# A change to a kernel

A Trainium2 kernel in raw Bass. Each change is traced through the code before it is run; then its result is given, and at the end why.

## The inputs

From the reference program:

~~~python
D_MODEL = 1024
BATCH = 1
SEQ = 256
DEPTH = 2
D_FF = 2816
NORM_EPS = 1e-6
HY_WIDTH = D_MODEL // 4
HY_ORDER = 2
HY_SHORT = 3
HY_BANDS = 16
HY_EMB = 1 + 2 * HY_BANDS
HY_FILTER_HIDDEN = 64
HY_FAST_DECAY_PCT = 0.3
HY_SLOW_DECAY_PCT = 1.5
HY_DECAY_TARGET = 1e-2
HY_DECAY_SHIFT = 0.0
HY_IN = (HY_ORDER + 1) * HY_WIDTH
MLA_HEADS = 4
MLA_QK_NOPE = 128
MLA_QK_ROPE = 64
MLA_V_HEAD = 128
MLA_Q_LORA = D_MODEL // 4
MLA_KV_LORA = D_MODEL // 8
MLA_WIDTH = MLA_HEADS * MLA_V_HEAD
ROPE_BASE = 10000.0
Q_BLOCK = 128
GLA_HEADS = 4
GLA_WIDTH = D_MODEL // 4
GLA_KEY = GLA_WIDTH // 2
GLA_DK = GLA_KEY // GLA_HEADS
GLA_DV = GLA_WIDTH // GLA_HEADS
GLA_GATE_RANK = 16
GLA_GATE_NORM = 16.0
GLA_CHUNK = 64
MIX_WIDTH = HY_WIDTH + MLA_WIDTH + GLA_WIDTH
IN_SPLITS = (HY_IN, MLA_Q_LORA, MLA_KV_LORA, MLA_QK_ROPE, GLA_KEY, GLA_KEY, GLA_WIDTH, GLA_GATE_RANK, GLA_GATE_RANK, GLA_WIDTH)
IN_WIDTH = sum(IN_SPLITS)
kernel_name = 'hybrid_hyena_mla_gla_macaron_encoder'
~~~

The reference program's inputs, by name, type and shape:

~~~text
x: float32 [1, 256, 1024]
ffn1_norm: float32 [2, 1024]
ffn1_w_gate: float32 [2, 1024, 2816]
ffn1_w_up: float32 [2, 1024, 2816]
ffn1_w_down: float32 [2, 2816, 1024]
mix_norm: float32 [2, 1024]
w_in: float32 [2, 1024, 2016]
hy_conv_w: float32 [2, 3, 768]
hy_conv_b: float32 [2, 768]
hy_filt_w1: float32 [2, 33, 64]
hy_filt_b1: float32 [2, 64]
hy_filt_freq1: float32 [2, 64]
hy_filt_w2: float32 [2, 64, 64]
hy_filt_b2: float32 [2, 64]
hy_filt_freq2: float32 [2, 64]
hy_filt_w3: float32 [2, 64, 1024]
hy_skip: float32 [2, 2, 256]
hy_out_norm: float32 [2, 256]
mla_q_norm: float32 [2, 256]
mla_w_uq: float32 [2, 256, 768]
mla_kv_norm: float32 [2, 128]
mla_w_ukv: float32 [2, 128, 1024]
mla_out_norm: float32 [2, 512]
gla_w_gate_fwd: float32 [2, 16, 128]
gla_b_gate_fwd: float32 [2, 128]
gla_w_gate_bwd: float32 [2, 16, 128]
gla_b_gate_bwd: float32 [2, 128]
gla_head_norm: float32 [2, 64]
w_out: float32 [2, 1024, 1024]
ffn2_norm: float32 [2, 1024]
ffn2_w_gate: float32 [2, 1024, 2816]
ffn2_w_up: float32 [2, 1024, 2816]
ffn2_w_down: float32 [2, 2816, 1024]
final_norm: float32 [1024]
~~~

## The kernel

This version passes the check below. Parts that the changes do not touch are left out, as marked.

~~~python
from contextlib import ExitStack
import math
import numpy as np
import concourse.bass as bass
from concourse import mybir
F32 = mybir.dt.float32
F32R = mybir.dt.float32r
U8 = mybir.dt.uint8
ACT = mybir.ActivationFunctionType
ALU = mybir.AluOpType
AX = mybir.AxisListType
P = 128
SEQ, D, FF, DEPTH = 256, 1024, 2816, 2
T = SEQ // P
KD = D // P
CH = FF // 256
RING = 3
# ... lines 18 to 22 left out
SLOTS = FFN2 + FFN_SLOTS
# ... lines 24 to 30 left out
MLA_SCALE = float(DN + DR) ** -0.5
# ... lines 32 to 46 left out
TURNS = 4
# ... lines 48 to 50 left out
        self.sem, self.per = sem, per
    def at(self, l, v=1):
        return l * self.per + v
def pos(n):
    return (n + 1) % RING
def build(nc, x_d, w_d, par_d, cst_d, fil_d, gate_d, dft_d, rope_d, mask_d, fin_d, out_d):
    with ExitStack() as ctx:
        def sb(name, shape, dt=F32):
            return ctx.enter_context(nc.sbuf_tensor(name, shape, dt))
        def mark(name, per):
            return Mark(ctx.enter_context(nc.semaphore(name)), per)
        raw = [sb(f"w_raw{i}", [P, 4, 512]) for i in range(RING)]
        WH = [sb(f"w_high{i}", [P, 4, 512], F32R) for i in range(RING)]
        WL = [sb(f"w_low{i}", [P, 4, 512], F32R) for i in range(RING)]
        x = sb("x", [P, T, D])
        xn = sb("x_normed", [P, T, D])
        XB = sb("xT_split", [P, KD, 2, SEQ], F32R)
        XH, XL = XB[:, :, 0, :], XB[:, :, 1, :]
# ... lines 69 to 78 left out
        par = sb("par", [P, NPAR])
# ... lines 80 to 114 left out
        G = view(4, SEQ)
# ... lines 116 to 122 left out
        part, both = NV[:, 0], NV[:, 1]
        XG = [v.rearrange("p a b -> p (a b)") for v in (Y, TT)]
        fil = scratch[:, 0:NFIL]
        at = NFIL
        H1, H2 = view(SEQ, at=at), view(SEQ, at=at + SEQ)
        ARG, TURN = view(SEQ, at=at + 2 * SEQ), view(SEQ, at=at + 3 * SEQ)
        HW = view(2, T, 512, at=at + 4 * SEQ)
        HS = view(T, 512, at=at + 4 * SEQ + 2048)
        HD = view(T, 512, at=at + 4 * SEQ + 3072)
        assert at + 4 * SEQ + 4096 <= filter_cols
        PS = ctx.enter_context(nc.psum_tensor("psum", [P, 8, 512], F32))
        s_in0, s_in1, s_cst, s_par0, s_par1, s_in = (mark(n, 0) for n in (
            "x_first_half", "x_second_half", "identity_landed", "params_landed", "next_params_landed", "constants_landed"))
        landed = [mark(f"slot_landed{i}", SLOTS // RING * 16) for i in range(RING)]
        quarter = [mark(f"first_quarter{i}", 0) for i in range(8)]
        s_qh, s_ql, s_col = mark("quarter_high", 0), mark("quarter_low", 0), mark("spare_column", 0)
        s_hi, s_lo, s_used = mark("slot_high", SLOTS), mark("slot_low", SLOTS), mark("slot_used", SLOTS)
        s_par, s_mask, s_kz = mark("params_copied", 1), mark("masks_made", 0), mark("k_rope_zeros", 0)
        s_fil1, s_fil = mark("filter_mlp_landed", 16), mark("filter_pack_landed", 48)
        s_x = mark("x_updated", 4 * NORMS)
# ... lines 143 to 149 stand in the diff
        f_rd = mark("filter_mm_read", 2)
        f_mm, f_arg, f_sin = mark("filter_mm", 2), mark("sine_argument", 2), mark("sine", 2)
        f_w3, f_hw, f_hs = mark("filter_taps", 4), mark("taps_windowed", 4), mark("taps_summed", 1)
        k_mm, k_oc, k_ev = mark("filter_dft", 4), mark("filter_odd_copied", 2), mark("filter_spectrum", 2)
        c_base, c_conv, c_tr, c_nat = mark("conv_centre", 6), mark("conv_done", 6), mark("conv_turned", 3), mark("conv_natural", 3)
        g_qk, g_in, g_z, g_az = mark("gla_qk", 1), mark("gate_in", 1), mark("gate_mm", 1), mark("gate_logits", 1)
        g_ln, g_g0 = mark("gate_log", 1), mark("gate_exponents", 1)
        g_e, g_lq, g_gu = mark("level_exp", LEVELS), mark("level_qk", LEVELS), mark("level_exponents", LEVELS - 1)
        g_ls, g_la = mark("level_scores", LEVELS + 1), mark("level_scores_kept", LEVELS + 1)
        g_vr = mark("gla_vr", 2)
        g_o, g_sq, g_s8, g_r8, g_y, g_r = (mark(n, 1) for n in ("gla_out", "gla_squares", "gla_sums", "gla_rstd", "gla_y", "gla_silu"))
        q_ss, q_r, q_n, q_kt, q_kr = (mark(n, 1) for n in ("latent_squares", "latent_rstd", "latent_normed", "k_rope_products", "k_rope"))
        q_tr, q_hi, q_lo, q_krt = mark("latent_turned", 2), mark("latent_high", 2), mark("latent_low", 2), mark("k_rope_turned_copied", 1)
        a_qn, a_qt, a_qr, a_qtr, a_qre = mark("q_copied", 2), mark("q_rope_products", 1), mark("q_rope", 1), mark("q_rope_turned", 1), mark("q_rope_copied", 1)
        a_km, a_vm, a_kn, a_v = mark("first_keys", 1), mark("values", 1), mark("k_copied", 2), mark("v_copied", 2)
        a_s, a_mx, a_p, a_pt, a_pte = (mark(n, 2) for n in ("scores", "score_max", "probs", "probs_turned", "probs_turned_copied"))
        a_o, a_oe = mark("attended", 2), mark("attended_scaled", 2)
        a_sq, a_r, a_y = mark("mla_squares", 2), mark("mla_rstd", 1), mark("mla_y", 1)
        h_oc, h_pr, h_y, h_inv, h_z = (mark(n, 2) for n in ("hy_odd_copied", "hy_parts_joined", "hy_spectrum", "hy_inverse", "hy_gated"))
        h_u = mark("hy_dft", 4)
        h_sq, h_r, h_yy = mark("hy_squares", 2), mark("hy_rstd", 1), mark("hy_y", 1)
        s_step = {n: mark(f"step_{n}", 0) for n in ("pe", "pool", "dve")}
        chain = {n: mark(f"order_{n}", LINKS[n]) for n in LINKS}
# ... lines 173 to 192 left out
        def halves(v):
            return v.rearrange("p (t m) -> p t m", t=T)
        def in_order(v):
            return halves(v)
# ... lines 197 to 200 left out
        def _(e):
# ... lines 202 to 204 left out
            def stream(first, last):
                with e.Fori(first, last) as i:
                    for u in range(RING):
                        e.wait_ge(s_lo.sem, (i - 1) * RING + u + 1)
                        fetch(i * RING + u, pos(u))
            def half_x(n, m):
                c = slice(n * 512, (n + 1) * 512)
# ... lines 212 to 229 left out
            for i, (t, n) in enumerate(((0, 0), (0, 1), (1, 0))):
                e.wait_ge(s_y.sem, i + 1)
                c = slice(n * 512, (n + 1) * 512)
# ... lines 233 to 235 left out
        def _(e):
# ... lines 237 to 240 left out
            def rstd(l, m, v, src, dst, inv, n, done):
                e.wait_ge(m.sem, m.at(l, v))
                a, b = st[:, src:src + n], st[:, dst:dst + n]
                link(l, e.tensor_tensor(b, a, cst[:, inv:inv + n], ALU.mult))
# ... lines 245 to 250 left out
                    for n in range(2):
                        e.wait_ge(s_ss.sem, s_ss.at(l, 4 * j + parts(j).index((t, n)) + 1))
                        s = st[:, T_SS + 2 * t + n:T_SS + 2 * t + n + 1]
                        if n == 0:
                            link(ll, e.tensor_tensor(r, s, cst[:, I_D:I_D + 1], ALU.add))
                        else:
                            link(ll, e.tensor_tensor(r, r, s, ALU.add))
                    e.tensor_tensor(r, r, cst[:, I_POW:I_POW + 1], ALU.pow).then_inc(s_rstd.sem, 1)
            def levels(l, b):
                B = 1 << b
                e.wait_ge(g_e.sem, g_e.at(l, b + 1))
                g = [G[:, n, :].rearrange("p (a w b) -> p a w b", w=2, b=B) for n in range(4)]
                n = SEQ // (2 * B)
                sb_, pf, sf, pb_ = g
                def add(to, side, of, oside, i, last=False):
                    o = of[:, :, oside, i:i + 1].to_broadcast([P, n, B])
                    return e.tensor_tensor(to[:, :, side, :], to[:, :, side, :], o, ALU.add)
                link(l, add(sf, 0, pf, 1, B - 1))
                link(l, add(pb_, 1, sb_, 0, 0))
# ... lines 270 to 276 stand in the diff
                e.dma_start(wg[64:96, :, :].rearrange("p a b -> p (a b)"), gate_d[bass.ds(l, 1), :, :].rearrange("s p n -> (s p) n")).then_inc(s_fil.sem, 16)
                x_rstd(l, 0)
                x_rstd(l, 1)
                for o in range(2):
                    for p in range(T):
                        e.wait_ge(f_hw.sem, f_hw.at(l, o * 2 + p + 1))
                        a, b = HW[:, o, p, 0:256], HW[:, o, p, 256:512]
                        link(l, e.tensor_tensor(HS[:, p, o * 256:(o + 1) * 256], a, b, ALU.add))
                        link(l, e.tensor_tensor(HD[:, p, o * 256:(o + 1) * 256], a, b, ALU.subtract))
                e.tensor_tensor(HS[0:1, 0, :], HS[0:1, 0, :], fil[0:1, F_SKIP:F_SKIP + 512], ALU.add).then_inc(f_hs.sem, 1)
                rstd(l, q_ss, 1, T_S4, T_R4, I_CQ, 4, q_r)
                e.wait_ge(q_kt.sem, q_kt.at(l))
                e.tensor_tensor(xn[:, :, 640:704], KT[:, 0], KT[:, 1], ALU.add).then_inc(q_kr.sem, 1)
                levels(l, 0)
                levels(l, 1)
                levels(l, 2)
                levels(l, 3)
                levels(l, 4)
                levels(l, 5)
                rstd(l, h_sq, 2, T_SH, T_RH, I_H, 2, h_r)
                levels(l, 6)
                rstd(l, a_sq, 2, T_SM, T_RM, I_M, 2, a_r)
# ... lines 299 to 305 stand in the diff
        @block.scalar
        def _(e):
            link = linker(e, "act")
            e.dma_start(cst[:], cst_d).then_inc(s_cst.sem, 16)
            e.dma_start(par[:], par_d[:, 0:NPAR]).then_inc(s_par0.sem, 16)
            e.dma_start(par_next[:].rearrange("p a b -> p (a b)"), par_d[:, NPAR:]).then_inc(s_par1.sem, 16)
            def hi(l, n, occ=None):
                p, k = (pos(n), n // RING + 1) if occ is None else occ
                e.wait_ge(landed[p].sem, l * landed[p].per + k * 16)
                e.wait_ge(s_used.sem, l * SLOTS + n + 1)
                e.activation(filled(WH[p], n), filled(raw[p], n), ACT.Copy).then_inc(s_hi.sem, 1)
            def hi_part(n, q):
                e.wait_ge(quarter[4 * n + q].sem, 16)
                e.activation(WH[pos(n)][:, q, :], raw[pos(n)][:, q, :], ACT.Copy).then_inc((s_qh if q < 3 else s_hi).sem, 1)
            def squares(l, j):
                for i, (t, n) in enumerate(parts(j)):
                    c = T_SS + 2 * t + n
                    if l == 0 and j == 0:
                        e.wait_ge((s_in0, s_in1)[n].sem, 16)
                    else:
                        e.wait_ge(s_x.sem, s_x.at(l, 4 * j + 1 + i))
                    e.activation(xn[:, t, n * 512:(n + 1) * 512], x[:, t, n * 512:(n + 1) * 512], ACT.Square,
                                 accum_out=st[:, c:c + 1]).then_inc(s_ss.sem, 1)
# ... lines 329 to 336 stand in the diff
                for g in range(4):
                    turned_high(l, turn, g, g, (2 * g, 2 * g + 1), col)
                hi(l, slot + 1)
            def turned(l, j, turn, col, slot):
                e.wait_ge(s_par.sem, s_par.at(l))
                for g in range(4):
                    turned_high(l, turn, g, X_BANKS[g], (2 * g, 2 * g + 1), col)
                    if l == 0 and slot == 0:
                        hi_part(0, g)
                if l == 0 and slot == 0:
                    for q in range(4):
                        hi_part(1, q)
                else:
                    hi(l, slot + 1)
                squares(l, j)
            def rstd_row(l, f):
                e.wait_ge(s_rm.sem, s_rm.at(l, f + 1))
                e.activation(row, PS[:, 0, 0:SEQ], ACT.Copy, scale=float(D) ** 0.5).then_inc(s_rc.sem, 1)
            def part_copy(l, q, f, slot):
                e.wait_ge(s_used.sem, used(l, slot))
                e.activation(part, PS[:, 4 + 2 * f:6 + 2 * f, SEQ:2 * SEQ], ACT.Copy).then_inc(s_part.sem, 1)
# ... lines 358 to 360 left out
            def ht_high(l, q, f, pr):
                e.wait_ge(s_h.sem, s_h.at(l, 2 * q + f + 1))
                e.activation(HHB[pr][:, f, :], hid[:, f, :], ACT.Copy).then_inc(s_hh.sem, 1)
# ... lines 364 to 366 left out
            def ffn(l, f, base, j, turn, col):
                if f:
                    hi(l, base)
                turned(l, j, turn, col, base)
# ... lines 371 to 376 left out
                def chunk(c, pr):
                    q = f * CH + (c - 1)
                    for h in range(2):
                        if c is not first:
                            part_copy(l, q, h, base + 3 * c - 4 + h)
                        silu(l, q, h)
                        if c is first and h == 0:
                            part_copy(l, q, 1, base + 1)
                        if c is not first:
# ... lines 386 to 388 left out
                first = 1
                chunk(first, 1)
# ... lines 391 to 404 left out
            def copy(dst, src, m=None, **kw):
                r = e.activation(dst, src, ACT.Copy, **kw)
                if m is not None:
                    r.then_inc(m.sem, 1)
            def conv_centre(tile, bank, dst):
                e.activation(C[:, dst, :], PS[:, bank, 0:SEQ], ACT.Identity, scale=par[:, C_W1 + tile:C_W1 + tile + 1],
                             bias=par[:, C_CB + tile:C_CB + tile + 1]).then_inc(c_base.sem, 1)
            def natural(l, n, which, bank):
                e.wait_ge(c_tr.sem, c_tr.at(l, n))
                copy(NV[:, which].rearrange("p a b -> p (a b)"), PS[:, bank, :], c_nat)
# ... lines 415 to 417 left out
            def spectrum_odd(l, o, bank):
                e.wait_ge(h_u.sem, h_u.at(l, 2 * o + 1))
                copy(ODD[:, 0], PS[:, bank, :], h_oc)
            def level_exp(l, b):
# ... lines 422 to 427 left out
                for n in range(2):
                    first = G[:, 2 * n:2 * n + 1, 0:1]
                    src = bass.AP(first.tensor, first.offset, [first.ap[0], [2 * B, SEQ // (2 * B)], [SEQ + B, 2], [1, B]])
# ... lines 431 to 433 left out
            def blocks_keep(l, b, bank):
                B = 1 << b
                e.wait_ge(g_ls.sem, g_ls.at(l, b + 2))
                for i in range(P // B):
                    rows_, c = slice(i * B, (i + 1) * B), (i ^ 1) * B
                    r = e.activation(AD[rows_, :, :, c:c + B], PS[rows_, bank:bank + 4, 0:256].rearrange("p h (t c) -> p h t c", t=T)[:, :, :, c:c + B], ACT.Copy)
                r.then_inc(g_la.sem, 1)
            def probs(l, s):
# ... lines 442 to 444 left out
                for h in range(H):
                    c = T_MX + 4 * s + h
                    r = e.activation(PE_[:, h, :], PS[:, 4 + 2 * s + h // 2, (h % 2) * SEQ:(h % 2 + 1) * SEQ], ACT.Exp,
                                     scale=MLA_SCALE, bias=st[:, c:c + 1], accum_out=st[:, T_RS + 4 * s + h:T_RS + 4 * s + h + 1])
# ... lines 449 to 455 left out
            for l in range(DEPTH):
                linked["act"] = 0
                e.activation(st[:, NST:NST + 1], st[:, NST:NST + 1], ACT.Copy)
# ... lines 459 to 482 left out
                copy(QK[:, 0, :], PS[:, 2, 0:SEQ], scale=GDK ** -0.5)
# ... lines 484 to 487 left out
                for n in range(2):
                    r = e.activation(HH[:, n, :], PS[:, 5, n * SEQ:(n + 1) * SEQ], ACT.Copy, scale=par[:, C_QN + n:C_QN + n + 1])
# ... lines 490 to 494 left out
                copy(KVH[:], PS[:, 6, 0:SEQ], q_hi, scale=par[:, C_KVN:C_KVN + 1])
# ... lines 496 to 498 left out
                link(l, e.activation(Z[:, 1], Z[:, 1], ACT.Exp, scale=-1.0))
# ... lines 500 to 545 left out
                for t in range(T):
                    v = xn[:, t, 0:256]
                    r = e.activation(v, v, ACT.Copy, scale=st[:, T_RH + t:T_RH + t + 1])
                r.then_inc(h_yy.sem, 1)
                probs_turned(l, 1)
                turned_high(l, 2, 0, Y_BANKS[0], Y_TILES[0], C_GO, by_parity)
# ... lines 552 to 558 left out
                turned_high(l, 2, 1, Y_BANKS[1], Y_TILES[1], C_GO)
                turned_high(l, 2, 2, Y_BANKS[2], Y_TILES[2], C_GO)
# ... lines 561 to 564 left out
                turned_high(l, 2, 3, Y_BANKS[3], Y_TILES[3], C_GO)
                ffn(l, 1, FFN2, 2, 3, C_G2)
                if l < DEPTH - 1:
                    hi(l, SLOTS)
            squares(DEPTH, 0)
            c = slice(512, 1024)
            e.wait_ge(s_rstd.sem, s_rstd.at(DEPTH, 2))
            e.wait_ge(s_xg.sem, 4)
            e.activation(xn[:, 1, c], XG[1][:, c], ACT.Copy, scale=rstd_col(0, 1)).then_inc(s_ya.sem, 1)
            e.wait_ge(s_ya.sem, 1)
            e.dma_start(out_d[P:2 * P, c], xn[:, 1, c]).then_inc(s_out.sem, 16)
        @block.vector
        def _(e):
            link = linker(e, "dve")
            gain = C.rearrange("p a b -> p (a b)")
            def lo(l, n, p=None):
                p = pos(n) if p is None else p
                e.wait_ge(s_hi.sem, s_hi.at(l, n + 1))
                e.tensor_tensor(filled(WL[p], n), filled(raw[p], n), filled(WH[p], n).bitcast(F32), ALU.subtract).then_inc(s_lo.sem, 1)
            def lo_part(n, q):
                e.wait_ge(*((s_qh.sem, 3 * n + q + 1) if q < 3 else (s_hi.sem, n + 1)))
# ... lines 586 to 596 stand in the diff
            def norm_low(l, turn, col, banks=range(4)):
                for g in range(4):
                    turned_low(l, turn, g, banks[g], (2 * g, 2 * g + 1), col)
            def add_parts(l, q, f):
                e.wait_ge(s_part.sem, s_part.at(l, 2 * q + f + 1))
                e.tensor_tensor(both, PS[:, 4 + 2 * f:6 + 2 * f, 0:SEQ], part, ALU.add).then_inc(s_both.sem, 1)
            def gate_normed(l, q, f):
                e.wait_ge(s_both.sem, s_both.at(l, 2 * q + f + 1))
                e.tensor_tensor(hid[:, f, :], both[:, 0, :], row, ALU.mult).then_inc(s_gn.sem, 1)
            def gate(l, q, f, pr):
                e.wait_ge(s_silu.sem, s_silu.at(l, 2 * q + f + 1))
                e.scalar_tensor_tensor(out=hid[:, f, :], in0=both[:, 1, :], scalar=0.5 * float(D) ** 0.5, in1=sg[:, f, :],
                                       op0=ALU.mult, op1=ALU.mult).then_inc(s_h.sem, 1)
            def ht_low(l, q, f, pr):
                e.wait_ge(s_hh.sem, s_hh.at(l, 2 * q + f + 1))
                e.tensor_tensor(HLB[pr][:, f, :], hid[:, f, :], HHB[pr][:, f, :].bitcast(F32), ALU.subtract).then_inc(s_hl.sem, 1)
            def update(l, slot, j):
                for i, (t, n) in enumerate(parts(j + 1)):
                    if t * n:
# ... lines 616 to 621 left out
                    e.scalar_tensor_tensor(out=xs, in0=PS[:, t * 2 + n, :], scalar=1.0 if j == 1 else rstd_col(j, t), in1=xs,
                                           op0=ALU.mult, op1=ALU.add).then_inc(s_x.sem, 1)
                    if l == DEPTH - 1 and j == 2:
                        c = slice(n * 512, (n + 1) * 512)
                        e.wait_ge(s_gain.sem, 1)
                        e.wait_ge(s_x.sem, s_x.at(l, 4 * j + 4 + i + 1))
                        e.tensor_tensor(XG[t][:, c], x[:, t, c], gain[:, c], ALU.mult).then_inc(s_xg.sem, 1)
            def argument(l, n, bank, b, f):
                e.wait_ge(f_mm.sem, f_mm.at(l, n + 1))
                a, t = ARG[0:HYF], TURN[0:HYF]
                e.tensor_scalar(a, PS[0:HYF, bank, 0:SEQ], par[0:HYF, b:b + 1], par[0:HYF, f:f + 1], ALU.add, ALU.mult).then_inc(f_rd.sem, 1)
                e.wait_ge(f_rd.sem, f_rd.at(l, n + 1))
                link(l, e.tensor_scalar(t, a, 1 / (2 * math.pi), ROUND, ALU.mult, ALU.add))
                link(l, e.tensor_scalar(t, t, -ROUND, None, ALU.add))
                for c in (TWO_PI_A, TWO_PI_B, TWO_PI_C):
                    link(l, e.scalar_tensor_tensor(out=a, in0=t, scalar=-c, in1=a, op0=ALU.mult, op1=ALU.add))
                e.tensor_scalar(a, a, PI_F, -PI_F, ALU.min, ALU.max).then_inc(f_arg.sem, 1)
            def ffn(l, f, base, j, turn, col):
                if l == 0 and f == 0:
                    for g in range(4):
                        turned_low(l, turn, g, X_BANKS[g], (2 * g, 2 * g + 1), col)
# ... lines 643 to 645 left out
                else:
                    norm_low(l, turn, col, X_BANKS)
# ... lines 648 to 653 left out
                def chunk(c, pr):
                    q = f * CH + (c - 1)
                    for h in range(2):
                        if c is not first:
# ... lines 658 to 660 left out
                        if c is not first:
# ... lines 662 to 666 left out
                    if f == 0 and c is first:
                        argument(l, 1, 3, C_FB2, C_FF2)
                    lo(l, base + 3 * c + 1, pos(base + 1))
                first = 1
                e.wait_ge(s_rc.sem, s_rc.at(l, f + 1))
                chunk(first, 1)
# ... lines 673 to 690 left out
                else:
                    e.wait_ge(s_in.sem, 16 * (N_IN + 1))
                    e.tensor_scalar(gain, gain, float(D) ** 0.5, None, ALU.mult).then_inc(s_gain.sem, 1)
                update(l, base + FFN_SLOTS - 1, 2 * f)
            def taps(l, n, tile, bank, dst):
                e.wait_ge(c_base.sem, c_base.at(l, n))
                link(l, e.scalar_tensor_tensor(out=C[:, dst, 1:SEQ], in0=PS[:, bank, 0:SEQ - 1], scalar=par[:, C_W0 + tile:C_W0 + tile + 1],
                                               in1=C[:, dst, 1:SEQ], op0=ALU.mult, op1=ALU.add))
                e.scalar_tensor_tensor(out=C[:, dst, 0:SEQ - 1], in0=PS[:, bank, 1:SEQ], scalar=par[:, C_W2 + tile:C_W2 + tile + 1],
                                       in1=C[:, dst, 0:SEQ - 1], op0=ALU.mult, op1=ALU.add).then_inc(c_conv.sem, 1)
            def level_qk(l, b):
# ... lines 702 to 704 left out
                e.tensor_tensor(QKL[b % 4], QK, sg[:], ALU.mult).then_inc(g_lq.sem, 1)
            def level_keep(l, b, bank=0):
# ... lines 707 to 712 left out
                e.copy_predicated(AD, m, PS[:, bank:bank + 4, 0:256].rearrange("p h (t c) -> p h t c", t=T)).then_inc(g_la.sem, 1)
            def score_max(l, s):
# ... lines 715 to 717 left out
                e.tensor_scalar(st[:, c:c + 4], st[:, c:c + 4], -MLA_SCALE, None, ALU.mult).then_inc(a_mx.sem, 1)
            def attended(l, s):
# ... lines 720 to 724 left out
                e.tensor_tensor(xn[:, s, 256:768].rearrange("p (h d) -> p h d", h=H), PS[:, 4 + 2 * s, :].rearrange("p (h d) -> p h d", h=H),
                                r, ALU.mult).then_inc(a_oe.sem, 1)
            def spectrum(l, part, dst):
# ... lines 728 to 731 left out
                e.tensor_tensor(dst[:, 1, :], PS[:, 4, :], odd, ALU.subtract).then_inc(k_ev.sem, 1)
            def join(l, o, b):
# ... lines 734 to 739 left out
                e.tensor_tensor(C[:, 2:4, :], even, odd, ALU.subtract).then_inc(h_pr.sem, 1)
            def pairs(v):
                return v.rearrange("p (j c) n -> p j c n", c=2)
            def multiply(l, o):
# ... lines 744 to 746 left out
                e.tensor_tensor(pairs(Y), pairs(C), both(KA[:]), ALU.mult)
                link(l, e.tensor_tensor(pairs(TT), pairs(C), both(KI[:]), ALU.mult))
            def combine(l):
                y, t = pairs(Y), pairs(TT)
                e.tensor_tensor(y[:, :, 0, :], y[:, :, 0, :], t[:, :, 1, :], ALU.subtract)
                link(l, e.tensor_tensor(y[:, :, 1, :], y[:, :, 1, :], t[:, :, 0, :], ALU.add))
            def fold(l):
                e.tensor_tensor(C[:, 0:2, :], Y[:, 0:2, :], Y[:, 2:4, :], ALU.add)
                e.tensor_tensor(C[:, 2:4, :], Y[:, 0:2, :], Y[:, 2:4, :], ALU.subtract).then_inc(h_y.sem, 1)
            def gated(l, o, b):
# ... lines 757 to 760 left out
                e.tensor_tensor(dst, PS[:, b, :].rearrange("p (t n) -> p t n", t=T), NV[:, 1 + o], ALU.mult).then_inc(h_z.sem, 1)
# ... lines 762 to 764 left out
            for l in range(DEPTH):
# ... lines 766 to 770 left out
                def window(o, p):
                    e.wait_ge(f_w3.sem, f_w3.at(l, o * 2 + p + 1))
                    e.tensor_tensor(HW[:, o, p, :], PS[:, TAP_BANKS[o * 2 + p], :], fil[:, F_WIN + p * 512:F_WIN + (p + 1) * 512],
                                    ALU.mult).then_inc(f_hw.sem, 1)
# ... lines 775 to 784 left out
                for t in range(T):
                    for n, (a, b) in enumerate(((0, 256), (256, 384))):
                        c = T_R4 + 2 * t + n
                        r = e.tensor_scalar(xn[:, t, 256 + a:256 + b], PS[:, 5 + t, a:b], st[:, c:c + 1], None, ALU.mult)
                r.then_inc(q_n.sem, 1)
                kr = PS[:, 5:7, 384:448]
                e.tensor_tensor(KT[:, 0], kr, rope[:, 0], ALU.mult)
                e.tensor_tensor(KT[:, 1, :, 0:32], kr[:, :, 32:64], rope[:, 1, :, 0:32], ALU.mult)
                e.tensor_tensor(KT[:, 1, :, 32:64], kr[:, :, 0:32], rope[:, 1, :, 32:64], ALU.mult).then_inc(q_kt.sem, 1)
# ... lines 794 to 798 left out
                for n in range(2):
                    r = e.scalar_tensor_tensor(out=HL[:, n, :], in0=PS[:, 5, n * SEQ:(n + 1) * SEQ], scalar=par[:, C_QN + n:C_QN + n + 1],
                                               in1=HH[:, n, :].bitcast(F32), op0=ALU.mult, op1=ALU.subtract)
# ... lines 802 to 805 left out
                for d in range(2):
                    r = e.tensor_scalar(Z[:, 0, d, :], PS[:, 7, d * SEQ:(d + 1) * SEQ], par[:, C_BG + d:C_BG + d + 1], None, ALU.add)
# ... lines 808 to 810 left out
                e.scalar_tensor_tensor(out=KVL[:], in0=PS[:, 6, 0:SEQ], scalar=par[:, C_KVN:C_KVN + 1],
                                       in1=KVH[:].bitcast(F32), op0=ALU.mult, op1=ALU.subtract).then_inc(q_lo.sem, 1)
                lo(l, S_G4 + 1)
                e.wait_ge(g_ln.sem, g_ln.at(l))
                link(l, e.tensor_scalar(Z[:, 0], Z[:, 0], 0.0, 1 / 16, ALU.min, ALU.mult))
                e.scalar_tensor_tensor(out=G[:, 1, :], in0=Z[:, 1, 0, :], scalar=-1 / 16, in1=Z[:, 0, 0, :], op0=ALU.mult, op1=ALU.add)
                e.scalar_tensor_tensor(out=G[:, 0, :], in0=Z[:, 1, 1, :], scalar=-1 / 16, in1=Z[:, 0, 1, :], op0=ALU.mult, op1=ALU.add).then_inc(g_g0.sem, 1)
# ... lines 818 to 835 left out
                e.tensor_tensor(t1, q, rp(0, 0, 64), ALU.mult)
                e.tensor_tensor(t2[:, :, :, 0:32], q[:, :, :, 32:64], rp(1, 0, 32), ALU.mult)
                e.tensor_tensor(t2[:, :, :, 32:64], q[:, :, :, 0:32], rp(1, 32, 64), ALU.mult).then_inc(a_qt.sem, 1)
# ... lines 839 to 860 left out
                turned_low(l, 2, 0, Y_BANKS[0], Y_TILES[0], C_GO, by_parity)
# ... lines 862 to 864 left out
                for t in range(T):
                    v = xn[:, t, 256:768]
                    r = e.tensor_scalar(v, v, st[:, T_RM + t:T_RM + t + 1], None, ALU.mult)
                r.then_inc(a_y.sem, 1)
                lo(l, S_WO + 1)
                turned_low(l, 2, 1, Y_BANKS[1], Y_TILES[1], C_GO)
                lo(l, S_WO + 2)
                turned_low(l, 2, 2, Y_BANKS[2], Y_TILES[2], C_GO)
# ... lines 873 to 878 left out
                link(l, e.tensor_tensor(og, PS[:, 7, :].rearrange("p (n d) -> p n d", d=GDV), r8, ALU.mult))
                e.wait_ge(g_r.sem, g_r.at(l))
                e.tensor_tensor(xn[:, :, 768:1024], hid[:], RG, ALU.mult).then_inc(g_y.sem, 1)
                turned_low(l, 2, 3, Y_BANKS[3], Y_TILES[3], C_GO)
# ... lines 883 to 887 left out
            for t in range(T):
                e.wait_ge(s_rstd.sem, s_rstd.at(DEPTH, t + 1))
                for n in range(2 - t):
                    c = slice(n * 512, (n + 1) * 512)
                    e.tensor_scalar(xn[:, t, c], XG[t][:, c], rstd_col(0, t), None, ALU.mult).then_inc(s_y.sem, 1)
        @block.tensor
        def _(e):
# ... lines 895 to 900 left out
            def split_passes(out, ah, al, k):
                e.matmul(out, ah, XB[:, k, :, :], start=k == 0, stop=False)
                return e.matmul(out[:, 0:SEQ], al, XH[:, k, :], start=False, stop=k == KD - 1)
            def turn_group(l, j, g, bank, tiles):
                for n, k in enumerate(tiles):
                    for t in range(T):
                        r = e.transpose(PS[:, bank, n * SEQ + t * P:n * SEQ + (t + 1) * P], xn[:, t, k * P:(k + 1) * P], ident)
                r.then_inc(s_tr.sem, 1)
            def norm(l):
                for t in range(T):
                    e.wait_ge(s_dg.sem, s_dg.at(l, t + 1))
                    for k in range(KD):
                        if t == 0 and k == 6:
                            e.wait_ge(s_x.sem, s_x.at(l, 8))
                        r = e.matmul(PS[:, k // 2, (k % 2) * SEQ + t * P:(k % 2) * SEQ + (t + 1) * P], x[:, t, k * P:(k + 1) * P], diag[:, t, :],
                                     start=True, stop=True)
                        if t == 1 and k % 2:
                            r.then_inc(s_tr.sem, 1)
            def turn_x(l, j):
                for g in range(4):
                    if l == 0 and j == 0:
                        e.wait_ge((s_in0 if g < 2 else s_in1).sem, 16)
                    else:
                        e.wait_ge(s_x.sem, s_x.at(l, 4 * j + (2 if g < 2 else 4)))
                    for n in range(2):
                        k = 2 * g + n
                        for t in range(T):
                            r = e.transpose(PS[:, X_BANKS[g], n * SEQ + t * P:n * SEQ + (t + 1) * P], x[:, t, k * P:(k + 1) * P], ident)
                    r.then_inc(s_tr.sem, 1)
            def rstd_row(l, j, f):
                for t in range(T):
                    e.wait_ge(s_rstd.sem, s_rstd.at(l, 2 * j + t + 1))
# ... lines 933 to 940 stand in the diff
                for t in range(T):
                    for kk in range(4):
                        k = half * 4 + kk
                        x_tile(l, turn, k, t == 0)
                        r = passes(PS[:, banks[t], 0:width], XH[:, k, t * P:(t + 1) * P], XL[:, k, t * P:(t + 1) * P],
                                   WH[p][:, kk, 0:width], WL[p][:, kk, 0:width], k == 0, k == KD - 1)
                    if inc is not None and t == 0:
                        r.then_inc(inc.sem, 1)
                return r
            def columns(l, turn, n, half, tiles):
                p = pos(n)
                e.wait_ge(s_lo.sem, s_lo.at(l, n + 1))
                for kk in range(4):
                    k = half * 4 + kk
                    x_tile(l, turn, k, True)
                    for c, b in tiles:
                        r = passes(PS[:, b, 0:SEQ], WH[p][:, kk, c:c + P], WL[p][:, kk, c:c + P], XH[:, k, :], XL[:, k, :], k == 0, k == KD - 1)
                return r
            def down(l, n, p, q, pr, first, last, f):
                e.wait_ge(s_lo.sem, s_lo.at(l, n + 1))
                if first:
                    e.wait_ge(s_rc.sem, s_rc.at(l, f + 1))
                order = [(h, t, m) for t, m in parts(2 * f + 1) for h in range(2)] if last else \
                    [(h, t, m) for h in range(2) for t in range(T) for m in range(2)]
                for h, t, m in order:
                    if t == 0 and m == 0:
                        e.wait_ge(s_hl.sem, s_hl.at(l, 2 * q + h + 1))
                    if f == 0 and first and h == 0 and t * m:
                        e.wait_ge(f_rd.sem, f_rd.at(l, 2))
                    r = passes(PS[:, t * 2 + m, :], HHB[pr][:, h, t * P:(t + 1) * P], HLB[pr][:, h, t * P:(t + 1) * P],
                               WH[p][:, h * 2 + m, :], WL[p][:, h * 2 + m, :], first and h == 0, last and h == 1)
                    if last and h == 1 and t * m == 0:
                        r.then_inc(s_sum.sem, 1)
                r.then_inc(s_used.sem, 1)
            def gate_up(l, turn, n, p, half, pr, first):
# ... lines 976 to 989 stand in the diff
                    e.wait_ge(s_fil1.sem, s_fil1.at(l, 16))
                else:
                    e.wait_ge(f_sin.sem, f_sin.at(l, n))
                hold(e, "pe")
                e.matmul(PS[0:HYF, bank, 0:SEQ], fil[0:rows_, w:w + HYF], src[0:rows_], start=True, stop=True).then_inc(f_mm.sem, 1)
            def taps_mm(l, o):
                for p in range(T):
                    e.matmul(PS[:, TAP_BANKS[o * 2 + p], :], H2[0:HYF, p * P:(p + 1) * P], fil[0:HYF, F_W3 + o * 512:F_W3 + (o + 1) * 512],
                             start=True, stop=True).then_inc(f_w3.sem, 1)
            def ffn(l, f, base, j, turn):
                turn_x(l, j)
                gate_up(l, turn, base, pos(base), 0, 0, True)
                if f == 0:
                    filter_mm(l, 0, F_W1, fil[:, F_Z:F_Z + SEQ], HYE, 3)
                gate_up(l, turn, base + 1, pos(base + 1), 1, 0, True)
                rstd_row(l, j, f)
                def chunk(c, pr, first=False):
                    q = f * CH + (c - 1)
                    e.wait_ge(s_both.sem, s_both.at(l, 2 * q + 1))
                    gate_up(l, turn, base + 3 * c - 1, pos(base + 2), 0, pr, False)
                    if f == 0 and first:
                        filter_mm(l, 1, F_W2, H1, HYF, 3)
                    e.wait_ge(s_both.sem, s_both.at(l, 2 * q + 2))
                    gate_up(l, turn, base + 3 * c, pos(base), 1, pr, False)
                    down(l, base + 3 * c + 1, pos(base + 1), q, 1 - pr, first, False, f)
# ... lines 1015 to 1021 left out
            def level_scores(l, b, bank=0):
# ... lines 1023 to 1026 left out
                for t in range(T):
                    o = t if b < LEVELS - 1 else 1 - t
                    for h in range(H):
                        r = e.matmul(PS[:, bank + h, t * P:(t + 1) * P], qk[32 * h:32 * h + 32, 1, t * P:(t + 1) * P],
# ... lines 1031 to 1041 left out
            def hy_inverse(l, o, b, halves=range(T)):
                e.wait_ge(h_y.sem, h_y.at(l, o + 1))
                for t in halves:
# ... lines 1045 to 1065 left out
            def turn_conv(l, dst, bank):
                for t in range(T):
                    for j in range(2):
                        r = e.transpose(PS[:, bank, t * 256 + j * P:t * 256 + (j + 1) * P], by_parity(C[:, dst + j, :])[:, t, :], ident)
                r.then_inc(c_tr.sem, 1)
            def project(l, g, t, i, m):
                p, k = pos(S_WO + g), Y_TILES[g][i]
                r = passes(PS[:, t * 2 + m, :], XH[:, k, t * P:(t + 1) * P], XL[:, k, t * P:(t + 1) * P],
                           WH[p][:, 2 * i + m, :], WL[p][:, 2 * i + m, :], g == 0 and i == 0, g == 3 and i == 1)
# ... lines 1075 to 1077 left out
            for l in range(DEPTH):
# ... lines 1079 to 1117 left out
                def keys(heads):
                    p = pos(S_UKV)
                    for h in heads:
                        r = passes(PS[:, (4, 1)[h // 2], (h % 2) * SEQ:(h % 2 + 1) * SEQ], WH[p][:, 0, h * P:(h + 1) * P],
                                   WL[p][:, 0, h * P:(h + 1) * P], KVH[:], KVL[:], True, True)
                    return r
                def value(t, bank):
                    p = pos(S_UKV)
                    return passes(PS[:, bank, :], KVH[:, t * P:(t + 1) * P], KVL[:, t * P:(t + 1) * P], WH[p][:, 1, :], WL[p][:, 1, :], True, True)
# ... lines 1127 to 1135 left out
                e.wait_ge(s_lo.sem, s_lo.at(l, S_UQN + 1))
                p = pos(S_UQN)
                for h in range(H):
                    for k in range(2):
                        r = passes(PS[:, 2 + h // 2, (h % 2) * SEQ:(h % 2 + 1) * SEQ], WH[p][:, k, h * P:(h + 1) * P], WL[p][:, k, h * P:(h + 1) * P],
                                   HH[:, k, :], HL[:, k, :], k == 0, k == 1)
                r.then_inc(s_used.sem, 1)
                e.wait_ge(s_lo.sem, s_lo.at(l, S_UQR + 1))
                p = pos(S_UQR)
                for t in range(T):
                    for k in range(2):
                        r = passes(PS[:, 7, t * 256:(t + 1) * 256], HH[:, k, t * P:(t + 1) * P], HL[:, k, t * P:(t + 1) * P],
                                   WH[p][:, k, 0:256], WL[p][:, k, 0:256], k == 0, k == 1)
                r.then_inc(s_used.sem, 1)
                hy_inverse(l, 0, 0).then_inc(h_inv.sem, 1)
                e.wait_ge(s_lo.sem, s_lo.at(l, S_UKV + 1))
# ... lines 1152 to 1163 left out
                e.wait_ge(s_lo.sem, s_lo.at(l, S_UKV + 1))
# ... lines 1165 to 1168 left out
                e.wait_ge(s_lo.sem, s_lo.at(l, S_UKV + 1))
# ... lines 1170 to 1184 left out
                level_scores(l, 0)
                scores(l, 1, (3,))
                e.wait_ge(a_v.sem, a_v.at(l, 1))
                scores(l, 0, (2,))
                scores(l, 0, (3,)).then_inc(a_s.sem, 1)
                level_scores(l, 1)
                hy_inverse(l, 1, 6).then_inc(h_inv.sem, 1)
                level_scores(l, 2)
                e.wait_ge(h_z.sem, h_z.at(l, 2))
                scores(l, 1, (0,))
                scores(l, 1, (1,)).then_inc(a_s.sem, 1)
                turn_probs(l, 0)
                level_scores(l, 3)
                attend(l, 0)
                level_scores(l, 4)
                turn_probs(l, 1)
                e.wait_ge(h_yy.sem, h_yy.at(l, 1))
                turn_group(l, 2, 0, Y_BANKS[0], Y_TILES[0])
                level_scores(l, 5)
# ... lines 1204 to 1210 stand in the diff
                level_scores(l, 6, 4)
                for m in range(2):
                    project(l, 0, 0, 1, m)
                level_scores(l, 7, 4)
                for m in range(2):
                    project(l, 0, 1, 0, m)
                e.wait_ge(g_la.sem, g_la.at(l, LEVELS + 1))
                e.wait_ge(a_y.sem, a_y.at(l, 1))
                for g in range(1, 3):
                    turn_group(l, 2, g, Y_BANKS[g], Y_TILES[g])
                project(l, 0, 1, 1, 0)
                project(l, 0, 1, 1, 1).then_inc(s_used.sem, 1)
                for s in range(T):
                    for h in range(H):
                        for t in range(T):
                            a = AD[:, h, s, :] if t == s else AC[:, h, t, :]
                            r = e.matmul(PS[:, 7, s * 256 + h * GDV:s * 256 + (h + 1) * GDV], a, VG[:, t, h * GDV:(h + 1) * GDV],
# ... lines 1228 to 1234 stand in the diff
                r.then_inc(s_used.sem, 1)
# ... lines 1236 to 1248 stand in the diff
                r.then_inc(s_used.sem, 1)
                ffn(l, 1, FFN2, 2, 3)
        assert linked == LINKS, linked
N_IN = 3
def ffn_slots(gate, up, down):
    out, last = [], None
    for c in range(CH):
        at = slice(c * 256, (c + 1) * 256)
        for half in range(2):
            r = slice(at.start + half * P, at.start + (half + 1) * P)
            a = np.stack([gate[:, r].reshape(KD, P, P), up[:, r].reshape(KD, P, P)], 2)
            out.append(a.transpose(1, 0, 2, 3).reshape(P, SLOT))
        if last is not None:
            out.append(last)
        last = down[at].reshape(2, P, D).transpose(1, 0, 2).reshape(P, SLOT)
    return out + [last]
def mix_slots(w_in, w_uq, w_ukv, w_out):
    def two(cols):
        w = np.zeros((D, 512), np.float32)
        at = 0
# ... lines 1269 to 1325 left out
def kernel(**inputs):
# ... lines 1327 to 1332 left out
    slots, par = [], np.zeros((P, DEPTH + 1, NPAR), f32)
    fil, gates = np.zeros((DEPTH, P, NFIL), f32), np.zeros((DEPTH, 32, 2 * P), f32)
    for l in range(DEPTH):
# ... lines 1336 to 1340 left out
        q = par[:, l]
# ... lines 1342 to 1363 left out
    arrays = {"x": a["x"][0], "w": np.stack(slots), "par": par.reshape(P, -1), "cst": k["cst"], "fil": fil, "gates": gates,
# ... lines 1365 to 1372 left out
~~~

## The check

Each version is built for the chip and then run in the instruction-level simulator with its race detector on. The run must end, and the outputs must be finite and agree with the reference within bounds. A version can fail by a data race, a semaphore race, a deadlock, NaN or inf, wrong values, a read of memory that it has not written, or a refusal by the build. The simulator fills memory that was never written with NaN and refuses most reads of bytes that still belong to an earlier tile. The race detector takes semaphore waits and drains, with what follows from them, as order. Queue order serves between TensorE's matmuls and transposes, except in the row-tile case below; on another engine it does not order a compute instruction's write after an earlier compute instruction's read, whatever the distance. It also counts as data races, when nothing orders them, two engines on one PSUM bank and 32-partition quadrant, reads included; two matmuls from different row tiles of one tiling mode into one bank and quadrant; and two Pool instructions in which different Q7 cores both read or both write the same 16 partitions, the cores being counted from each operand's start partition. A wait on an engine's compute instruction covers its earlier compute instructions. Most reads of SBUF or PSUM bytes last written under another tensor's name are refused, padding included.

## Change 1, to the kernel above

~~~diff
--- before.py
+++ after.py
@@ -143,7 +143,7 @@
         s_ss, s_rstd, s_dg = mark("squares_summed", 4 * NORMS), mark("rstd", 2 * NORMS), mark("rstd_diagonal", 2)
         s_rm, s_rc = mark("rstd_row", 2), mark("rstd_row_copied", 2)
         s_sum = mark("bank_summed", 3 * NORMS)
-        s_tr, s_xh, s_xl = (mark(n, 4 * TURNS) for n in ("turned", "turned_high", "turned_low"))
+        s_tr, s_xh, s_xl = (mark(n, m * TURNS) for n, m in (("turned", 4), ("turned_high", KD), ("turned_low", KD)))
         s_part, s_both = mark("part_copied", 4 * CH), mark("parts_added", 4 * CH)
         s_gn, s_silu, s_h, s_hh, s_hl = (mark(n, 4 * CH) for n in ("gate_normed", "silu", "hidden_done", "hT_high_done", "hT_low_done"))
         s_gain, s_xg, s_y, s_ya, s_out = (mark(n, 0) for n in ("final_gain", "x_gained", "final_normed", "final_quarter_normed", "out_landed"))
@@ -270,7 +270,7 @@
                 link(l, add(pf, 1, pf, 0, B - 1))
                 add(sb_, 0, sb_, 1, 0).then_inc(g_gu.sem, 1)
             with e.Fori(0, DEPTH) as l:
-                e.wait_ge(s_xh.sem, s_xh.at(l, 2))
+                e.wait_ge(s_xh.sem, s_xh.at(l, 4))
                 for rows_, a, b in ((HYF, F_Z, F_SKIP), (P, F_WIN, F_Z), (1, F_SKIP, NFIL)):
                     src = fil_d[bass.ds(l, 1), 0:rows_, a:b].rearrange("s p n -> (s p) n")
                     e.dma_start(fil[0:rows_, a:b], src).then_inc((s_fil1 if a == F_Z else s_fil).sem, 16)
@@ -299,7 +299,7 @@
                 rstd(l, g_s8, 1, T_S8, T_R8, I_G, 8, g_r8)
                 x_rstd(l, 2)
                 e.wait_ge(s_par1.sem, 16)
-                e.wait_ge(s_xl.sem, s_xl.at(l, 4 * TURNS))
+                e.wait_ge(s_xl.sem, s_xl.at(l, KD * TURNS))
                 hold(e, "pool")
                 e.tensor_copy(par[:], par_next[:, bass.ds(l, 1), :].rearrange("p a b -> p (a b)")).then_inc(s_par.sem, 1)
             x_rstd(DEPTH, 0, linker(e, "pool_end"), 0)
@@ -329,8 +329,7 @@
             def turned_high(l, j, g, bank, tiles, col, by=in_order):
                 e.wait_ge(s_tr.sem, s_tr.at(l, 4 * j + g + 1))
                 for n, k in enumerate(tiles):
-                    r = e.activation(by(XH[:, k, :]), halves(PS[:, bank, n * SEQ:(n + 1) * SEQ]), ACT.Copy, scale=par[:, col + k:col + k + 1])
-                r.then_inc(s_xh.sem, 1)
+                    e.activation(by(XH[:, k, :]), halves(PS[:, bank, n * SEQ:(n + 1) * SEQ]), ACT.Copy, scale=par[:, col + k:col + k + 1]).then_inc(s_xh.sem, 1)
             def norm(l, turn, col, slot):
                 hi(l, slot)
                 squares(l, 1)
@@ -586,11 +585,10 @@
                 e.tensor_tensor(WL[pos(n)][:, q, :], raw[pos(n)][:, q, :], WH[pos(n)][:, q, :].bitcast(F32),
                                 ALU.subtract).then_inc((s_ql if q < 3 else s_lo).sem, 1)
             def turned_low(l, j, g, bank, tiles, col, by=in_order):
-                e.wait_ge(s_xh.sem, s_xh.at(l, 4 * j + g + 1))
                 for n, k in enumerate(tiles):
-                    r = e.scalar_tensor_tensor(out=by(XL[:, k, :]), in0=halves(PS[:, bank, n * SEQ:(n + 1) * SEQ]), scalar=par[:, col + k:col + k + 1],
-                                               in1=by(XH[:, k, :].bitcast(F32)), op0=ALU.mult, op1=ALU.subtract)
-                r.then_inc(s_xl.sem, 1)
+                    e.wait_ge(s_xh.sem, s_xh.at(l, KD * j + 2 * g + n + 1))
+                    e.scalar_tensor_tensor(out=by(XL[:, k, :]), in0=halves(PS[:, bank, n * SEQ:(n + 1) * SEQ]), scalar=par[:, col + k:col + k + 1],
+                                           in1=by(XH[:, k, :].bitcast(F32)), op0=ALU.mult, op1=ALU.subtract).then_inc(s_xl.sem, 1)
             def diagonal(l, t):
                 e.wait_ge(s_rstd.sem, s_rstd.at(l, 2 + t + 1))
                 e.tensor_scalar(diag[:, t, :], ident, rstd_col(1, t), float(D) ** 0.5, ALU.mult, ALU.mult).then_inc(s_dg.sem, 1)
@@ -933,8 +931,8 @@
                     r = e.matmul(PS[:, 0, t * P:(t + 1) * P], rstd_col(j, t).to_broadcast([P, P]), ident, start=True, stop=True)
                 r.then_inc(s_rm.sem, 1)
             def x_tile(l, turn, k, first):
-                if first and k % 2 == 0:
-                    e.wait_ge(s_xl.sem, s_xl.at(l, 4 * turn + k // 2 + 1))
+                if first:
+                    e.wait_ge(s_xl.sem, s_xl.at(l, KD * turn + k + 1))
             def rows(l, turn, n, half, width, banks, inc=None):
                 p = pos(n)
                 e.wait_ge(s_lo.sem, s_lo.at(l, n + 1))
@@ -976,14 +974,14 @@
                 whole = not (l == 0 and first and turn == 0)
                 if whole:
                     e.wait_ge(s_lo.sem, s_lo.at(l, n + 1))
-                for g in range(2):
-                    for k in range(KD):
-                        if first:
-                            x_tile(l, turn, k, g == 0)
-                        if not whole and g == 0 and k % 2 == 0:
-                            e.wait_ge(*((s_ql.sem, 3 * n + k // 2 + 1) if k < 6 else (s_lo.sem, n + 1)))
-                        a = slice((k % 2) * 256 + g * P, (k % 2) * 256 + (g + 1) * P)
-                        r = split_passes(PS[:, 4 + 2 * half + g, :], WH[p][:, k // 2, a], WL[p][:, k // 2, a], k)
+                order = [(g, k) for k in range(KD) for g in range(2)] if first else [(g, k) for g in range(2) for k in range(KD)]
+                for g, k in order:
+                    if first:
+                        x_tile(l, turn, k, g == 0)
+                    if not whole and g == 0 and k % 2 == 0:
+                        e.wait_ge(*((s_ql.sem, 3 * n + k // 2 + 1) if k < 6 else (s_lo.sem, n + 1)))
+                    a = slice((k % 2) * 256 + g * P, (k % 2) * 256 + (g + 1) * P)
+                    r = split_passes(PS[:, 4 + 2 * half + g, :], WH[p][:, k // 2, a], WL[p][:, k // 2, a], k)
                 r.then_inc(s_used.sem, 1)
             def filter_mm(l, n, w, src, rows_, bank):
                 if n == 0:
@@ -1204,7 +1202,7 @@
                 attend(l, 1)
                 e.wait_ge(g_la.sem, g_la.at(l, 7))
                 e.wait_ge(s_lo.sem, s_lo.at(l, S_WO + 1))
-                e.wait_ge(s_xl.sem, s_xl.at(l, 9))
+                e.wait_ge(s_xl.sem, s_xl.at(l, 18))
                 for m in range(2):
                     project(l, 0, 0, 0, m)
                 e.wait_ge(a_oe.sem, a_oe.at(l, 2))
@@ -1228,7 +1226,7 @@
                                          start=(t == 0), stop=(t == T - 1))
                 r.then_inc(g_o.sem, 1)
                 e.wait_ge(s_lo.sem, s_lo.at(l, S_WO + 2))
-                e.wait_ge(s_xl.sem, s_xl.at(l, 10))
+                e.wait_ge(s_xl.sem, s_xl.at(l, 20))
                 for t, m in parts(2):
                     for i in range(2):
                         r = project(l, 1, t, i, m)
@@ -1236,13 +1234,13 @@
                 e.wait_ge(g_y.sem, g_y.at(l, 1))
                 turn_group(l, 2, 3, Y_BANKS[3], Y_TILES[3])
                 e.wait_ge(s_lo.sem, s_lo.at(l, S_WO + 3))
-                e.wait_ge(s_xl.sem, s_xl.at(l, 11))
+                e.wait_ge(s_xl.sem, s_xl.at(l, 22))
                 for t, m in parts(2):
                     for i in range(2):
                         r = project(l, 2, t, i, m)
                 r.then_inc(s_used.sem, 1)
                 e.wait_ge(s_lo.sem, s_lo.at(l, S_WO + 4))
-                e.wait_ge(s_xl.sem, s_xl.at(l, 12))
+                e.wait_ge(s_xl.sem, s_xl.at(l, 24))
                 for t, m in parts(2):
                     for i in range(2):
                         r = project(l, 3, t, i, m)
~~~

### Trace

1. The hunks in order.
- `s_xh` and `s_xl` change from 4 * TURNS = 16 to KD * TURNS = 32 per layer; `s_tr` stays at 16.
- The Pool wait before the filter loads goes from `s_xh.at(l, 2)` to `s_xh.at(l, 4)`.
- The Pool wait before the `par` copy goes from 16 to 32 on `s_xl`.
- `turned_high` (ScalarE) increments `s_xh` on each of its two activations. It reads a PSUM bank and writes XH.
- `turned_low` (VectorE) waits per tile and increments `s_xl` per tile. It reads the same bank and XH, and writes XL.
- `x_tile` waits for every k instead of every second k.
- `gate_up` takes k outside g when `first`. It touches banks 4 + 2 * half + g.
- The four projection waits become 18, 20, 22 and 24.

2. Counting comes first. KD = 1024 / 128 = 8 and TURNS = 4, so 32 tiles are turned per layer. Each `turned_high` call covers two tiles, with four calls per turn: 2 * 4 * 4 = 32 increments, which matches the new `per`. `at(l, v)` returns l * 32 + v, so layer 1 starts at 32, just where layer 0 ends. The transposes still make one `s_tr` increment per group, and ScalarE waits for 4 * j + g + 1, at most 16. These counts agree.

3. Do the positions of the tiles agree with the counts? In `turned_low`, turn j = 0, g = 0 waits for 1, then 2. Turn 1, g = 2 waits for 8 + 4 + 1 = 13, then 14. Turn 3, g = 3 ends with 24 + 6 + 1 + 1 = 32. For an in-order turn the tiles are (2g, 2g + 1), so `x_tile` with KD * turn + k + 1 names exactly the increment of tile k. Turn 2 uses `Y_TILES`, whose order is in a part left out, but the projections do not use `x_tile`. They wait for 16 + 2, 16 + 4, 16 + 6 and 16 + 8, both tiles of each group, as the old 9, 10, 11 and 12 did. That closes the indexing.

4. The Pool waits. The old `s_xh` count 2 meant groups 0 and 1 of turn 0; the new count 4 is their four tiles, the same point. The old `s_xl` count 16 was the last group of turn 3; 32 is its second tile. The copy into `par` therefore still follows every printed `turned_low`, and each of those follows its own high activation. Neither wait has moved earlier.

5. `gate_up` with the new order. For `first`, the sequence is (0,0), (1,0), (0,1), (1,1), up to (0,7), (1,7). `x_tile(l, turn, k, g == 0)` waits before the g = 0 product of each k, and g = 1 follows on the same queue. Could interleaved groups clear each other's written-bits? g = 0 writes bank 4 + 2 * half and g = 1 writes the next bank. The Trainium skill's PSUM page says that the clearing by a starting matmul covers only the 2 KiB bank of its output, so the groups stay apart. Within each bank, k still runs 0 to 7 with start at k = 0 and stop at k = 7. The partial-slot waits (`s_ql`, then `s_lo`) come at k = 0, 2, 4, 6 with g = 0, ahead of both g products. No trouble is found here.

6. `rows` and `columns`. `rows` calls `x_tile` with t == 0 for each k, so t = 1 finds all four tiles of its half ready. `columns` waits for every k. Each tile now has its own wait, and the old even-k wait for a whole group is replaced by two waits. The reads of XH and XL are covered, because a low increment comes after the wait on the matching high one.

7. Next comes the handoff between ScalarE and VectorE. The removed line `e.wait_ge(s_xh.sem, s_xh.at(l, 4 * j + g + 1))` held VectorE until the activation of the group's second tile had completed. What does the new wait hold? Take l = 0, j = 0, g = 0. ScalarE issues activation A0, reading `PS[:, X_BANKS[0], 0:256]` and taking `s_xh` to 1, then A1, reading `PS[:, X_BANKS[0], 256:512]` and taking it to 2. VectorE waits for 1 and then issues L0, reading `PS[:, X_BANKS[0], 0:256]`.

8. Is A1 ordered with L0? L0 needs only A0's increment. A1 has no wait on `s_xl` or any other VectorE semaphore: the single `wait_ge` on `s_tr` stands ahead of the loop. L0 has no wait on count 2; that wait comes only before L1. Nothing orders A1 and L0.

9. Does the difference in columns keep them apart? A bank holds 512 fp32 columns, and SEQ = 256 puts both tiles in one bank: n = 0 in columns 0 to 255 and n = 1 in columns 256 to 511. Both operands cover all 128 partitions, hence every quadrant. The PSUM page of the Trainium skill reports that a ScalarE read and a VectorE read of one bank and quadrant collide even on disjoint columns, and that colliding reads return wrong data. The check also counts reads by two engines on one bank and quadrant as a race. The suspicion therefore stands.

10. Does it hold beyond the first trip? For l = 0, j = 1, g = 2, L for n = 0 waits for 13 while ScalarE goes straight to the activation raising it to 14, on the same bank. For turn 3, g = 3, the pair is 31 and 32. The same code serves all 4 groups, 4 turns and 2 layers. In the first turn VectorE can arrive early, because it needs little more than `s_xh`, so the overlap in time is likely as well as unordered.

11. Could a deadlock or semaphore fault come earlier? `s_xh` is incremented only by ScalarE in queue order, and `s_xl` only by VectorE, so each count has one meaning. In the first FFN, the transposes of all four groups are issued before `gate_up`, so the tile waits do not block their own producers. Left-out lines may contain other users of these semaphores; nothing printed shows a cycle.

12. Weighing. Counts, projection waits and the new matmul order hold up. The fault is the per-tile release of VectorE while ScalarE's second read of the same PSUM bank is unordered. It is present on every schedule and first arises in the first group of the first turn, so the forecast is a PSUM bank conflict reported as a data race.

Verdict before the run: it fails with a data race (chance of passing: 4 in 100).

### Result

The version failed with a data race.

~~~text
PsumBankConflict: PSUM bank conflict (core 0): DVE READ(psum) and the earlier Activation READ(psum) both use PSUM bank 0, partitions 0-31, and nothing orders them: the earlier instruction is Activation instruction #6 and engine DVE is only synchronized with Activation instructions through #5.
Prior Instruction I-537 : ACT Activation out=[dt.float32r@xT_split_set+512:[[4096, 128], [1, 256]]] in=[dt.float32@psum_set+256:[[4096, 128], [1, 256]], 0, dt.float32@par_set+1:[[65, 128], [1, 1]], 0] func=ActivationFunctionType.Copy  update:S[turned_high]++1
Current Instruction I-1730 : DVE TensorScalarPtr wait:S[turned_high]>=1 out=[dt.float32r@xT_split_set+256:[[4096, 128], [1, 256]]] in=[dt.float32@psum_set:[[4096, 128], [1, 256]], dt.float32@par_set:[[65, 128], [1, 1]], dt.float32@xT_split_set:[[4096, 128], [1, 256]]] op0=AluOpType.mult reverse0=False op1=AluOpType.subtract reverse1=False apply_transpose=False is_tensor_scalar_addr=False is_scalar_tensor_tensor=True is_tensor_tensor_scan=False negate_second_output=False  update:S[turned_low]++1
~~~

## Trying a fix

Steps 7 to 9 found this: Activation instruction #6 is A1, reading `psum_set+256` of bank 0 and raising `turned_high` to 2; I-1730 is L0, waiting only for `turned_high` 1, so DVE is synchronized through #5.

~~~diff
--- before.py
+++ after.py
@@ -586,6 +586,6 @@
                                 ALU.subtract).then_inc((s_ql if q < 3 else s_lo).sem, 1)
             def turned_low(l, j, g, bank, tiles, col, by=in_order):
+                e.wait_ge(s_xh.sem, s_xh.at(l, KD * j + 2 * g + 2))
                 for n, k in enumerate(tiles):
-                    e.wait_ge(s_xh.sem, s_xh.at(l, KD * j + 2 * g + n + 1))
                     e.scalar_tensor_tensor(out=by(XL[:, k, :]), in0=halves(PS[:, bank, n * SEQ:(n + 1) * SEQ]), scalar=par[:, col + k:col + k + 1],
                                            in1=by(XH[:, k, :].bitcast(F32)), op0=ALU.mult, op1=ALU.subtract).then_inc(s_xl.sem, 1)
~~~

VectorE now waits for both ScalarE reads of a bank before its first read; the counts run 2, 4 to 32 per layer. Per-tile `s_xl` releases and the interleaved `gate_up` stay. The remaining risk is a left-out bank: the tensor engine may now write after a group's first low, while the second still reads its bank, and reaches bank 5 or 7 earlier. `X_BANKS` likely stays within 0 to 3, so passing is favoured. Chance of passing: 85 in 100.

The patched version passed the check.

The run confirms the one wait: both ScalarE reads of a bank precede VectorE's first. The patch cures the fault and gives up only the overlap of a group's first low with its second high; the patched version was not run on a chip. Per-tile `s_xl` stays, while `s_xh` still counts tiles though every printed wait on it is even. The forecast guessed `X_BANKS` from left-out lines; the pass reports no conflict there, and proves no hunk alone.

## Why change 1 failed

The rule that decides the case is that two engines on one bank and 32-partition quadrant conflict when nothing orders them, reads and disjoint columns included. It comes from the check and from the Trainium skill's PSUM page. Before the change, one increment per group on `r`, the second activation, met VectorE's wait ahead of the loop, so both ScalarE reads were over.

A chip could be harmed as well: that page reports mostly wrong data for colliding readers. This kernel on a chip is not run.

The trace in hindsight. The forecast before the first run was right. Steps 7 to 9 decided it. Recounted: 8 * 4 = 32 increments per layer, and counts 13 and 14, 31 and 32, hold. Step 3 left the order of `Y_TILES` open, as its lines are left out; the fault does not rest on it. The message confirms the pair of step 8 at the first group. The patched version keeps the per-tile `s_xh` and `s_xl` counts, the projection waits 18 to 24 and the new `gate_up` order, so the check accepts them together with the group wait. Step 10's likely overlap in time is not shown by any run.

To carry over. When a wait for a group is split into waits per tile, check whether any later instruction of the producer that nothing orders against the consumer released early reads or writes the same PSUM bank and quadrant; disjoint columns do not separate two engines there.
